# A change to a kernel

A Trainium2 kernel in Tile for eight cores. Each change is traced through the code before it is run; then its result is given, and at the end why.

## The inputs

From the reference program:

~~~python
D_MODEL = 1024
BATCH = 1
SEQ = 256
DEPTH = 1
N_MIXERS = 4
NORM_EPS = 1e-6
NEG_INF = -1e30
F32 = jnp.float32
MOBA_HEADS = 16
MOBA_HEAD_DIM = D_MODEL // MOBA_HEADS
MOBA_BLOCK = 256
MOBA_TOPK = 3
MOBA_Q_CHUNK = 16
RWKV_HEAD_DIM = 64
RWKV_HEADS = D_MODEL // RWKV_HEAD_DIM
RWKV_DECAY_LORA = 64
RWKV_AAA_LORA = 64
RWKV_GATE_LORA = 160
RWKV_GN_EPS = 64e-5
RWKV_N_MIX = 6
SSD_D_INNER = 2 * D_MODEL
SSD_HEAD_DIM = 64
SSD_HEADS = SSD_D_INNER // SSD_HEAD_DIM
SSD_GROUPS = 4
SSD_STATE = 128
SSD_CONV = 4
SSD_CHUNK = 128
SSD_CONV_DIM = SSD_D_INNER + 2 * SSD_GROUPS * SSD_STATE
SSD_IN_DIM = SSD_D_INNER + SSD_CONV_DIM + SSD_HEADS
SSD_NORM_EPS = 1e-5
CONF_KERNEL = 31
CONF_LN_EPS = 1e-5
D_FF = 2816
FFN_CONV = 3
kernel_name = 'hybrid_moba_rwkv7_ssd_conformer'
~~~

The reference program's inputs, by name, type and shape, before any split over the cores:

~~~text
x: bfloat16 [1, 256, 1024]
norm_mix: bfloat16 [1, 1024]
norm_ffn: bfloat16 [1, 1024]
norm_final: bfloat16 [1024]
ffn_w_up: bfloat16 [1, 1024, 5632]
ffn_conv_w: bfloat16 [1, 3, 5632]
ffn_conv_b: bfloat16 [1, 5632]
ffn_w_down: bfloat16 [1, 2816, 1024]
moba_w_qkv: bfloat16 [1, 1024, 3072]
moba_w_o: bfloat16 [1, 1024, 1024]
rwkv_mu: bfloat16 [0, 6, 1024]
rwkv_w_rkv: bfloat16 [0, 3, 1024, 1024]
rwkv_w0: bfloat16 [0, 1024]
rwkv_w1: bfloat16 [0, 1024, 64]
rwkv_w2: bfloat16 [0, 64, 1024]
rwkv_a0: bfloat16 [0, 1024]
rwkv_a1: bfloat16 [0, 1024, 64]
rwkv_a2: bfloat16 [0, 64, 1024]
rwkv_g1: bfloat16 [0, 1024, 160]
rwkv_g2: bfloat16 [0, 160, 1024]
rwkv_k_k: bfloat16 [0, 1024]
rwkv_k_a: bfloat16 [0, 1024]
rwkv_r_k: bfloat16 [0, 16, 64]
rwkv_gn_w: bfloat16 [0, 1024]
rwkv_gn_b: bfloat16 [0, 1024]
rwkv_w_o: bfloat16 [0, 1024, 1024]
ssd_w_in: bfloat16 [0, 1024, 5152]
ssd_conv_w: bfloat16 [0, 4, 3072]
ssd_conv_b: bfloat16 [0, 3072]
ssd_dt_bias: bfloat16 [0, 32]
ssd_a_log: bfloat16 [0, 32]
ssd_d: bfloat16 [0, 32]
ssd_norm_w: bfloat16 [0, 2048]
ssd_w_out: bfloat16 [0, 2048, 1024]
conf_w_pw1: bfloat16 [0, 1024, 2048]
conf_b_pw1: bfloat16 [0, 2048]
conf_dw_w: bfloat16 [0, 31, 1024]
conf_dw_b: bfloat16 [0, 1024]
conf_ln_w: bfloat16 [0, 1024]
conf_ln_b: bfloat16 [0, 1024]
conf_w_pw2: bfloat16 [0, 1024, 1024]
conf_b_pw2: bfloat16 [0, 1024]
~~~

## The kernel

This version passes the check below. Lines that stand in the diff are not repeated here, as marked.

~~~python
import concourse.bass as bass
from concourse import mybir
from concourse.masks import make_identity
RG = [list(range(8))]
BF = mybir.dt.bfloat16
F16 = mybir.dt.float16
F32 = mybir.dt.float32
# ... lines 8 to 17 stand in the diff
        "moba_w_o": (None, None, c8),
        "ffn_w_down": (None, c8, None),
    }
def kernel(tc, ins, outs):
    nc = tc.nc
    out = outs[0][0]
    x = ins["x"][0]
    wqkv = ins["moba_w_qkv"][0]
# ... lines 26 to 300 stand in the diff
~~~

## The check

Each version is built for the chip and then run in the instruction-level simulator with its race detector on. The run must end, and the outputs must be finite and agree with the reference within bounds. A version can fail by a data race, a semaphore race, a deadlock, NaN or inf, wrong values, a read of memory that it has not written, or a refusal by the build. The simulator fills memory that was never written with NaN and refuses most reads of bytes that still belong to an earlier tile. Tile gives a tile its slot at its first write; tiles of one tag take their slots in the order in which the code first writes them, while other ready work may be reordered; a deadlock over slots is found when the kernel is built. The race detector takes semaphore waits and drains, with what follows from them, as order. Queue order serves between TensorE's matmuls and transposes, except in the row-tile case below; on another engine it does not order a compute instruction's write after an earlier compute instruction's read, whatever the distance. It also counts as data races, when nothing orders them, two engines on one PSUM bank and 32-partition quadrant, reads included; two matmuls from different row tiles of one tiling mode into one bank and quadrant; and two Pool instructions in which different Q7 cores both read or both write the same 16 partitions, the cores being counted from each operand's start partition. A wait on an engine's compute instruction covers its earlier compute instructions. Most reads of SBUF or PSUM bytes last written under another tensor's name are refused, padding included.

## Change 1, to the kernel above

~~~diff
--- before.py
+++ after.py
@@ -8,10 +8,12 @@
 ALU = mybir.AluOpType
 AF = mybir.ActivationFunctionType
 AX = mybir.AxisListType
+ET = mybir.EngineType
 FT = [(0, 128), (128, 128), (256, 96)]
 FS = 352
 DFF = 2816
 EPS = 1e-6
+SEPS = 1024 * EPS
 def input_shard_spec():
     c8 = ("core_a", "core_b", "hbm")
     return {
@@ -26,275 +28,349 @@
     wo = ins["moba_w_o"][0]
     wup = ins["ffn_w_up"][0]
     wdn = ins["ffn_w_down"][0]
-    cw = ins["ffn_conv_w"][0]
-    cb = ins["ffn_conv_b"]
-    pid = nc.sync.partition_id()
+    cw = ins["ffn_conv_w"][0].rearrange("j (g f) -> (j g) f", g=2)
+    cb = ins["ffn_conv_b"][0].rearrange("(g f) -> g f", g=2)
     with tc.sbuf_pool(name="sb", bufs=1) as sb, tc.psum_pool(name="ps", bufs=1) as ps:
-        x_sb = sb.tile([128, 2, 1024], BF, name="x_sb")
-        for b in range(2):
-            nc.scalar.dma_start(out=x_sb[:, b, :], in_=x[b * 128:(b + 1) * 128, :])
-        rows = sb.tile([16, 128], BF, name="rows")
-        nc.scalar.dma_start(out=rows[0:8, :], in_=ins["norm_mix"][0].rearrange("(k p) -> k p", p=128))
-        nc.scalar.dma_start(out=rows[8:16, :], in_=ins["norm_ffn"][0].rearrange("(k p) -> k p", p=128))
-        w_sb = [sb.tile([128, 8, 128], BF, name=f"w{i}_sb") for i in range(3)]
-        for i in range(3):
-            nc.sync.dma_start(
-                out=w_sb[i][:],
-                in_=wqkv[:, bass.ds(pid * 128 + i * 1024, 128)].rearrange("(k p) e -> p k e", p=128))
-        xsl = sb.tile([128, 2, 128], BF, name="xsl")
-        nc.sync.dma_start(out=xsl[:], in_=x[:, bass.ds(pid * 128, 128)].rearrange("(b p) c -> p b c", p=128))
-        crow = sb.tile([8, FS], BF, name="crow")
-        nc.sync.dma_start(out=crow[0:3, :], in_=cw[:, bass.ds(pid * FS, FS)])
-        nc.sync.dma_start(out=crow[3:6, :], in_=cw[:, bass.ds(pid * FS + DFF, FS)])
-        nc.sync.dma_start(out=crow[6:7, :], in_=cb[:, bass.ds(pid * FS, FS)])
-        nc.sync.dma_start(out=crow[7:8, :], in_=cb[:, bass.ds(pid * FS + DFF, FS)])
-        wo_sb = sb.tile([128, 8, 128], BF, name="wo_sb")
-        nc.scalar.dma_start(out=wo_sb[:], in_=wo.rearrange("(k p) c -> p k c", p=128))
-        wup_sb = sb.tile([128, 8, 2, FS], BF, name="wup_sb")
-        for h in range(2):
-            for g in range(2):
+        oall = [sb.tile([128, 8, 128], BF, name=f"oall{b}") for b in range(2)]
+        xall = [sb.tile([128, 8, 128], BF, name=f"xall{b}") for b in range(2)]
+        sall = [sb.tile([128, 8, 1], F32, name=f"sall{b}") for b in range(2)]
+        rcv = [sb.tile([128, 1024], BF, name=f"rcv{b}") for b in range(2)]
+        yall = [sb.tile([64, 8, 256], BF, name=f"yall{b}") for b in range(2)]
+        shared = [t[:] for t in (*oall, *xall, *sall, *rcv, *yall)]
+        with tc.manual_schedule(engines={ET.PE, ET.Activation, ET.DVE, ET.Pool, ET.SP}), \
+                tc.collective(replica_groups=RG, shared_outs=shared, sems=10) as cc:
+            sems = list(cc.sems)
+            def gather(dst, src):
+                r = sems.pop()
+                inc = cc.remote_dma_broadcast_einops(dst, src, remote_sem=r, repeat="R p f -> S p R f")
+                cc.wait_inc(r, inc, acquire=[dst])
+            def alltoall(dst, src):
+                r = sems.pop()
+                inc = cc.remote_dma_broadcast_einops(dst, src, remote_sem=r, rearrange="R (S a) c -> S (R a) c")
+                cc.wait_inc(r, inc, acquire=[dst])
+            x_sb = sb.tile([128, 2, 1024], BF, name="x_sb")
+            for b in range(2):
+                nc.scalar.dma_start(out=x_sb[:, b, :], in_=x[b * 128:(b + 1) * 128, :])
+            rows = sb.tile([8, 128], BF, name="rows")
+            nc.sync.dma_start(out=rows[:], in_=ins["norm_mix"][0].rearrange("(k p) -> k p", p=128))
+            pid = nc.sync.partition_id()
+            w_sb = [sb.tile([128, 8, 128], BF, name=f"w{i}_sb") for i in range(3)]
+            for i in (1, 0, 2):
                 nc.sync.dma_start(
-                    out=wup_sb[:, 4 * h:4 * h + 4, g, :],
-                    in_=wup[512 * h:512 * h + 512, bass.ds(pid * FS + g * DFF, FS)].rearrange("(k p) e -> p k e", p=128))
-        wdn_sb = sb.tile([128, 3, 1024], BF, name="wdn_sb")
-        nc.scalar.dma_start(out=wdn_sb[:, 0:2, :], in_=wdn[0:256, :].rearrange("(t p) c -> p t c", p=128))
-        nc.scalar.dma_start(out=wdn_sb[0:96, 2, :], in_=wdn[256:352, :])
-        gf = sb.tile([64, 256], BF, name="gf")
-        for q in range(4):
-            nc.scalar.dma_start(
-                out=gf[q * 16:(q + 1) * 16, :],
-                in_=ins["norm_final"][q * 256:(q + 1) * 256].unsqueeze(0).broadcast_to([16, 256]))
-        identb = sb.tile([128, 128], BF, name="identb")
-        make_identity(nc, identb[:])
-        ident16 = sb.tile([128, 128], F16, name="ident16")
-        nc.vector.tensor_copy(ident16[:], identb[:])
-        identf = sb.tile([128, 128], F32, name="identf")
-        nc.vector.tensor_copy(identf[:], identb[:])
-        ident8 = sb.tile([128, 128], BF, name="ident8")
-        nc.vector.tensor_scalar(out=ident8[:], in0=identb[:], scalar1=0.125, scalar2=None, op0=ALU.mult)
-        onesb = sb.tile([128, 128], BF, name="onesb")
-        nc.vector.memset(onesb[:], 1.0)
-        mask = sb.tile([128, 3, 128], BF, name="mask")
-        nc.gpsimd.memset(mask[:], 0.0)
-        for j in (0, 2):
-            nc.gpsimd.affine_select(
-                out=mask[:, j, :], in_=mask[:, j, :], compare_op=ALU.is_ge, fill=-1e30,
-                base=0, pattern=[[-1, 128]], channel_multiplier=1)
-        zsel = sb.tile([128, 112], BF, name="zsel")
-        nc.vector.memset(zsel[:], 0.0)
-        with nc.allow_low_precision("one nonzero per sum"):
-            nc.vector.tensor_reduce(
-                out=zsel[:, 48:64], in_=identb[:].rearrange("p (r a) -> p a r", a=16), axis=AX.X, op=ALU.add)
-        msum = sb.tile([64, 4, 16], F32, name="msum")
-        for q in range(4):
-            nc.vector.tensor_reduce(
-                out=msum[:, q, :], in_=identf[0:64, 0:64].rearrange("p (r a) -> p a r", a=16), axis=AX.X, op=ALU.add)
-        half = sb.tile([128, 256], F32, name="half")
-        nc.vector.memset(half[:], -0.5)
-        junk = sb.tile([128, 2, 512], BF, name="junk")
-        ss = sb.tile([128, 2, 2], F32, name="ss")
-        ms = sb.tile([128, 2], F32, name="ms")
-        rs = sb.tile([128, 2], F32, name="rs")
-        xs = sb.tile([128, 2, 1024], F16, name="xs")
-        for b in range(2):
-            nc.scalar.activation(out=junk[:, 0, :], in_=x_sb[:, b, 0:512], func=AF.Square, accum_out=ss[:, b, 0:1])
-            nc.vector.scalar_tensor_tensor(
-                out=junk[:, 1, :], in0=x_sb[:, b, 512:1024], scalar=1.0, in1=x_sb[:, b, 512:1024],
-                op0=ALU.mult, op1=ALU.mult, accum_out=ss[:, b, 1:2])
-            nc.gpsimd.tensor_tensor(out=ms[:, b:b + 1], in0=ss[:, b, 0:1], in1=ss[:, b, 1:2], op=ALU.add)
-            nc.gpsimd.tensor_scalar(out=ms[:, b:b + 1], in0=ms[:, b:b + 1], scalar1=1.0 / 1024, scalar2=EPS,
+                    out=w_sb[i][:],
+                    in_=wqkv[:, bass.ds(pid * 128 + i * 1024, 128)].rearrange("(k p) e -> p k e", p=128))
+            wo_sb = sb.tile([128, 8, 128], BF, name="wo_sb")
+            nc.sync.dma_start(out=wo_sb[:], in_=wo.rearrange("(k p) c -> p k c", p=128))
+            xsl = sb.tile([128, 2, 128], BF, name="xsl")
+            nc.sync.dma_start(out=xsl[:], in_=x[:, bass.ds(pid * 128, 128)].rearrange("(b p) c -> p b c", p=128))
+            row2 = sb.tile([1, 128], BF, name="row2")
+            nc.sync.dma_start(out=row2[:], in_=ins["norm_ffn"][0:1, bass.ds(pid * 128, 128)])
+            crow = sb.tile([8, FS], BF, name="crow")
+            nc.sync.dma_start(out=crow[0:6, :], in_=cw[:, bass.ds(pid * FS, FS)])
+            nc.sync.dma_start(out=crow[6:8, :], in_=cb[:, bass.ds(pid * FS, FS)])
+            row3 = sb.tile([4, 256], BF, name="row3")
+            nc.sync.dma_start(out=row3[:], in_=ins["norm_final"].rearrange("(q f) -> q f", q=4))
+            wup_sb = sb.tile([128, 8, 2, FS], BF, name="wup_sb")
+            for h in range(2):
+                for g in range(2):
+                    nc.sync.dma_start(
+                        out=wup_sb[:, 4 * h:4 * h + 4, g, :],
+                        in_=wup[512 * h:512 * h + 512, bass.ds(pid * FS + g * DFF, FS)].rearrange("(k p) e -> p k e", p=128))
+            wdn_sb = sb.tile([128, 3, 1024], BF, name="wdn_sb")
+            nc.sync.dma_start(out=wdn_sb[:, 0:2, :], in_=wdn[0:256, :].rearrange("(t p) c -> p t c", p=128))
+            nc.sync.dma_start(out=wdn_sb[0:96, 2, :], in_=wdn[256:352, :])
+            dum = sb.tile([128, 512], BF, name="dum")
+            nc.vector.memset(dum[:], 0.0)
+            tiny = sb.tile([1, 8], F32, name="tiny")
+            nc.vector.memset(tiny[:], 0.0)
+            identb = sb.tile([128, 128], BF, name="identb")
+            make_identity(nc, identb[:])
+            mask = sb.tile([128, 3, 128], BF, name="mask")
+            nc.gpsimd.memset(mask[:], 0.0)
+            for j in (0, 2):
+                nc.gpsimd.affine_select(
+                    out=mask[:, j, :], in_=mask[:, j, :], compare_op=ALU.is_ge, fill=-1e30,
+                    base=0, pattern=[[-1, 128]], channel_multiplier=1)
+            nc.scalar.activation(out=tiny[:, 1:2], in_=tiny[:, 0:1], func=AF.Exp)
+            onesb = sb.tile([128, 1], BF, name="onesb")
+            nc.vector.memset(onesb[:], 1.0)
+            onesf = sb.tile([128, 128], F32, name="onesf")
+            nc.vector.memset(onesf[:], 1.0)
+            rsel = sb.tile([128, 1024], BF, name="rsel")
+            nc.vector.memset(rsel[:], 0.0)
+            ident16 = sb.tile([128, 128], F16, name="ident16")
+            nc.vector.tensor_copy(ident16[:], identb[:])
+            identf = sb.tile([128, 128], F32, name="identf")
+            nc.vector.tensor_copy(identf[:], identb[:])
+            def warm(n, tag, name, width=512):
+                d = ps.tile([128, 512], F32, name=name, tag=tag)
+                for _ in range(n):
+                    nc.tensor.matmul(d[:, 0:width], lhsT=dum[:, 0:128], rhs=dum[:, 0:width], start=True, stop=True)
+            warm(7, "p7", "wm0")
+            gp = ps.tile([128, 8], BF, name="gp", tag="p4")
+            nc.tensor.transpose(gp[:], rows[:], identb[0:8, 0:8])
+            gT = sb.tile([128, 8], F32, name="gT")
+            nc.vector.tensor_scalar(out=gT[:], in0=gp[:], scalar1=1.0 / 16, scalar2=None, op0=ALU.mult)
+            tps = [ps.tile([128, 2, 2, 128], BF, name=f"tp{kk}", tag=f"p{kk}") for kk in range(4)]
+            for b in range(2):
+                for k in range(8):
+                    nc.tensor.transpose(tps[k // 2][:, k % 2, b, :], x_sb[:, b, k * 128:(k + 1) * 128], identb[:])
+            junk = sb.tile([128, 2, 512], BF, name="junk")
+            ss = sb.tile([128, 2, 2], F32, name="ss")
+            ms = sb.tile([128, 2], F32, name="ms")
+            rs = sb.tile([128, 2], F32, name="rs")
+            for b in range(2):
+                nc.scalar.activation(out=junk[:, 0, :], in_=x_sb[:, b, 0:512], func=AF.Square, accum_out=ss[:, b, 0:1])
+                nc.vector.scalar_tensor_tensor(
+                    out=junk[:, 1, :], in0=x_sb[:, b, 512:1024], scalar=1.0, in1=x_sb[:, b, 512:1024],
+                    op0=ALU.mult, op1=ALU.mult, accum_out=ss[:, b, 1:2])
+            nc.vector.tensor_tensor(out=ms[:], in0=ss[:, :, 0], in1=ss[:, :, 1], op=ALU.add)
+            nc.gpsimd.tensor_scalar(out=ms[:], in0=ms[:], scalar1=2.0 ** -18, scalar2=SEPS * 2.0 ** -18,
                                     op0=ALU.mult, op1=ALU.add)
-            nc.gpsimd.tensor_tensor(out=rs[:, b:b + 1], in0=ms[:, b:b + 1], in1=half[:, 0:1], op=ALU.pow)
-            nc.vector.tensor_scalar(out=xs[:, b, :], in0=x_sb[:, b, :], scalar1=rs[:, b:b + 1], scalar2=None, op0=ALU.mult)
-        gp = ps.tile([128, 16], BF, name="gp", tag="misc")
-        nc.tensor.transpose(gp[:], rows[:], identb[0:16, 0:16])
-        gT = sb.tile([128, 16], F32, name="gT")
-        nc.vector.tensor_copy(gT[:], gp[:])
-        cp = ps.tile([128, 3, 8], BF, name="cp", tag="misc")
-        for t, (f0, fn) in enumerate(FT):
-            nc.tensor.transpose(cp[0:fn, t, :], crow[:, f0:f0 + fn], identb[0:8, 0:8])
-        cT = sb.tile([128, 3, 8], F32, name="cT")
-        nc.vector.tensor_copy(cT[:, 0:2, :], cp[:, 0:2, :])
-        nc.vector.tensor_copy(cT[0:96, 2, :], cp[0:96, 2, :])
-        hT = sb.tile([128, 8, 256], F16, name="hT")
-        for kk in range(4):
-            tp = ps.tile([128, 2, 2, 128], F16, name=f"tp{kk}", tag=f"t{kk % 2}")
-            for k2 in range(2):
-                for b in range(2):
-                    k = 2 * kk + k2
-                    nc.tensor.transpose(tp[:, k2, b, :], xs[:, b, k * 128:(k + 1) * 128], ident16[:])
-            for k2 in range(2):
-                k = 2 * kk + k2
-                src = tp[:, k2].rearrange("p b s -> p (b s)")
-                if k2 == 0:
+            nc.gpsimd.tensor_scalar(out=rs[:], in0=ms[:], scalar1=-0.5, scalar2=None, op0=ALU.pow)
+            hT = sb.tile([128, 8, 256], F16, name="hT")
+            dg = sb.tile([128, 2, 128], F32, name="dg")
+            for k in range(8):
+                src = tps[k // 2][:, k % 2].rearrange("p b s -> p (b s)")
+                if k % 2 == 0:
                     nc.scalar.activation(out=hT[:, k, :], in_=src, func=AF.Copy, scale=gT[:, k:k + 1])
                 else:
                     nc.vector.tensor_scalar(out=hT[:, k, :], in0=src, scalar1=gT[:, k:k + 1], scalar2=None, op0=ALU.mult)
-        qT = sb.tile([128, 256], F16, name="qT")
-        kT = sb.tile([128, 256], F16, name="kT")
-        v_sb = sb.tile([128, 2, 128], BF, name="v_sb")
-        qp = ps.tile([128, 256], F32, name="qp", tag="a0")
-        for k in range(8):
-            nc.tensor.matmul(qp[:], lhsT=w_sb[0][:, k, :], rhs=hT[:, k, :], start=k == 0, stop=k == 7)
-        nc.scalar.activation(out=qT[:], in_=qp[:], func=AF.Copy, scale=0.125)
-        kp = ps.tile([128, 256], F32, name="kp", tag="a1")
-        for k in range(8):
-            nc.tensor.matmul(kp[:], lhsT=w_sb[1][:, k, :], rhs=hT[:, k, :], start=k == 0, stop=k == 7)
-        nc.vector.tensor_copy(kT[:], kp[:])
-        P = sb.tile([128, 2, 2, 256], F16, name="P")
-        nm = sb.tile([128, 2, 2], F32, name="nm")
-        l = sb.tile([128, 2, 2], F32, name="l")
-        rl = sb.tile([128, 2, 2], F32, name="rl")
-        sps = []
-        for h in range(2):
-            hs = slice(64 * h, 64 * h + 64)
-            sp = ps.tile([128, 384], F32, name=f"sp{h}", tag=f"b{h}")
-            nc.tensor.matmul(sp[:], lhsT=identb[:], rhs=mask[:].rearrange("p j k -> p (j k)"), start=True, stop=True)
-            nc.tensor.matmul(sp[:, 0:128], lhsT=qT[hs, 0:128], rhs=kT[hs, 0:128], start=False, stop=True, skip_group_check=True)
-            nc.tensor.matmul(sp[:, 128:384], lhsT=qT[hs, 128:256], rhs=kT[hs, :], start=False, stop=True, skip_group_check=True)
-            sps.append(sp)
-        for h in range(2):
-            sp = sps[h]
-            for qb in range(2):
-                cols = slice(0, 128) if qb == 0 else slice(128, 384)
-                nk = 128 * (qb + 1)
-                nc.vector.tensor_reduce(out=nm[:, qb, h:h + 1], in_=sp[:, cols], axis=AX.X, op=ALU.max, negate=True)
-                nc.scalar.activation(out=P[:, qb, h, 0:nk], in_=sp[:, cols], func=AF.Exp,
-                                     bias=nm[:, qb, h:h + 1], accum_out=l[:, qb, h:h + 1])
-                nc.vector.reciprocal(out=rl[:, qb, h:h + 1], in_=l[:, qb, h:h + 1])
-                nc.vector.tensor_scalar(out=P[:, qb, h, 0:nk], in0=P[:, qb, h, 0:nk],
-                                        scalar1=rl[:, qb, h:h + 1], scalar2=None, op0=ALU.mult)
-        vp = ps.tile([128, 2, 128], F32, name="vp", tag="a0")
-        for b in range(2):
+                    if k == 5:
+                        for b in range(2):
+                            nc.vector.tensor_scalar(out=dg[:, b, :], in0=identf[:], scalar1=rs[:, b:b + 1], scalar2=None,
+                                                    op0=ALU.mult)
+            sps = [ps.tile([128, 384], F32, name=f"sp{h}", tag=f"p{h}") for h in range(2)]
+            kp = ps.tile([128, 256], F32, name="kp", tag="p5")
+            qp = ps.tile([128, 256], F32, name="qp", tag="p6")
+            rbp = ps.tile([128, 256], F32, name="rbp", tag="p4")
+            rb = sb.tile([128, 256], F32, name="rb")
+            qT = sb.tile([128, 256], F16, name="qT")
+            kT = sb.tile([128, 256], F16, name="kT")
+            v_sb = sb.tile([128, 2, 128], BF, name="v_sb")
             for k in range(8):
-                nc.tensor.matmul(vp[:, b, :], lhsT=hT[:, k, b * 128:(b + 1) * 128], rhs=w_sb[2][:, k, :],
-                                 start=k == 0, stop=k == 7)
-        nc.vector.tensor_copy(v_sb[:], vp[:])
-        PT = sb.tile([128, 2, 2, 256], BF, name="PT")
-        pt0 = ps.tile([128, 2, 128], F16, name="pt0", tag="t0")
-        for h in range(2):
-            nc.tensor.transpose(pt0[:, h, :], P[:, 0, h, 0:128], ident16[:])
-        nc.scalar.copy(PT[:, 0, :, 0:128], pt0[:])
-        pt1 = ps.tile([128, 2, 2, 128], F16, name="pt1", tag="t1")
-        for h in range(2):
-            for kb in range(2):
-                nc.tensor.transpose(pt1[:, kb, h, :], P[:, 1, h, kb * 128:(kb + 1) * 128], ident16[:])
-        nc.scalar.copy(PT[:, 0, :, 128:256], pt1[:, 0])
-        nc.vector.tensor_copy(PT[:, 1, :, 128:256], pt1[:, 1])
-        op = ps.tile([128, 256], F32, name="op", tag="a1")
-        for h in range(2):
-            hs = slice(64 * h, 64 * h + 64)
-            nc.tensor.matmul(op[hs, :], lhsT=v_sb[:, 0, hs], rhs=PT[:, 0, h, :], start=True, stop=True)
-            nc.tensor.matmul(op[hs, 128:256], lhsT=v_sb[:, 1, hs], rhs=PT[:, 1, h, 128:256], start=False, stop=True,
-                             skip_group_check=True)
-        oT = sb.tile([128, 256], BF, name="oT")
-        nc.vector.tensor_copy(oT[:], op[:])
-        oall = sb.tile([128, 8, 256], BF, name="oall")
-        with tc.collective(replica_groups=RG, shared_outs=[oall[:]], sems=1) as cc:
-            (r,) = cc.sems
-            inc = cc.remote_dma_broadcast_einops(oall[:], oT[:], remote_sem=r, repeat="R p f -> S p R f")
-            cc.wait_inc(r, inc, acquire=[oall[:]])
-        x1p = ps.tile([128, 256], F32, name="x1p", tag="a0")
-        for k in range(8):
-            nc.tensor.matmul(x1p[:], lhsT=wo_sb[:, k, :], rhs=oall[:, k, :], start=k == 0, stop=k == 7)
-        for b in range(2):
-            nc.tensor.matmul(x1p[:, b * 128:(b + 1) * 128], lhsT=xsl[:, b, :], rhs=identb[:], start=False, stop=True,
-                             skip_group_check=True)
-        x1T = sb.tile([128, 256], BF, name="x1T")
-        nc.vector.tensor_copy(x1T[:], x1p[:])
-        for k in range(8):
-            wk = wup_sb[:, k].rearrange("p g f -> p (g f)")
-            nc.vector.tensor_scalar(out=wk, in0=wk, scalar1=gT[:, 8 + k:9 + k], scalar2=None, op0=ALU.mult)
-        diag = sb.tile([128, 3, 6, 128], BF, name="diag")
-        for t, (f0, fn) in enumerate(FT):
-            for j in range(6):
-                nc.gpsimd.tensor_scalar(out=diag[0:fn, t, j, 0:fn], in0=identb[0:fn, 0:fn], scalar1=cT[0:fn, t, j:j + 1],
-                                        scalar2=None, op0=ALU.mult)
-        xall = sb.tile([128, 8, 256], BF, name="xall")
-        with tc.collective(replica_groups=RG, shared_outs=[xall[:]], sems=1) as cc:
-            (r,) = cc.sems
-            inc = cc.remote_dma_broadcast_einops(xall[:], x1T[:], remote_sem=r, repeat="R p f -> S p R f")
-            cc.wait_inc(r, inc, acquire=[xall[:]])
-        sq = sb.tile([128, 8, 256], BF, name="sq")
-        for i in range(4):
-            v = xall[:, 2 * i:2 * i + 2, :]
-            if i % 2 == 0:
-                nc.vector.tensor_tensor(out=sq[:, 2 * i:2 * i + 2, :], in0=v, in1=v, op=ALU.mult)
-            else:
-                nc.scalar.activation(out=sq[:, 2 * i:2 * i + 2, :], in_=v, func=AF.Square)
-        stp = ps.tile([128, 256], F32, name="stp", tag="misc")
-        for k in range(8):
-            nc.tensor.matmul(stp[:], lhsT=onesb[:], rhs=sq[:, k, :], start=k == 0, stop=k == 7)
-        rb = sb.tile([128, 256], F32, name="rb")
-        nc.vector.tensor_scalar(out=rb[:], in0=stp[:], scalar1=1.0 / 1024, scalar2=EPS, op0=ALU.mult, op1=ALU.add)
-        nc.gpsimd.tensor_tensor(out=rb[:], in0=rb[:], in1=half[:], op=ALU.pow)
-        u_sb = sb.tile([128, 3, 2, 258], BF, name="u_sb")
-        nc.gpsimd.memset(u_sb[:, :, :, 0:2], 0.0)
-        hid = sb.tile([128, 3, 256], BF, name="hid")
-        sg = sb.tile([128, 3, 256], F32, name="sg")
-        utags = ["t0", "t1", "b0", "b1", "a0", "a1"]
-        up_t = []
-        for t, (f0, fn) in enumerate(FT):
-            for g in range(2):
-                up = ps.tile([128, 256], F32, name=f"up{t}{g}", tag=utags[2 * t + g])
+                nc.tensor.matmul(kp[:], lhsT=w_sb[1][:, k, :], rhs=hT[:, k, :], start=k == 0, stop=k == 7)
+            nc.tensor.matmul(rbp[:], lhsT=onesf[:], rhs=dg[:].rearrange("p b s -> p (b s)"), start=True, stop=True)
+            nc.scalar.copy(rb[:], rbp[:])
+            nc.vector.tensor_tensor(out=kT[:], in0=kp[:], in1=rb[:], op=ALU.mult)
+            for h in range(2):
+                nc.tensor.matmul(sps[h][:], lhsT=identb[:], rhs=mask[:].rearrange("p j k -> p (j k)"), start=True, stop=True)
+            for k in range(8):
+                nc.tensor.matmul(qp[:], lhsT=w_sb[0][:, k, :], rhs=hT[:, k, :], start=k == 0, stop=k == 7)
+            nc.vector.scalar_tensor_tensor(out=qT[:], in0=qp[:], scalar=0.125, in1=rb[:], op0=ALU.mult, op1=ALU.mult)
+            for h in range(2):
+                hs = slice(64 * h, 64 * h + 64)
+                nc.tensor.matmul(sps[h][:, 0:128], lhsT=qT[hs, 0:128], rhs=kT[hs, 0:128], start=False, stop=True,
+                                 skip_group_check=True)
+                nc.tensor.matmul(sps[h][:, 128:384], lhsT=qT[hs, 128:256], rhs=kT[hs, :], start=False, stop=True,
+                                 skip_group_check=True)
+            vp = ps.tile([128, 2, 128], F32, name="vp", tag="p7")
+            for b in range(2):
                 for k in range(8):
-                    nc.tensor.matmul(up[0:fn, :], lhsT=wup_sb[:, k, g, f0:f0 + fn], rhs=xall[:, k, :],
+                    nc.tensor.matmul(vp[:, b, :], lhsT=hT[:, k, b * 128:(b + 1) * 128], rhs=w_sb[2][:, k, :],
                                      start=k == 0, stop=k == 7)
-                up_t.append(up)
-        for t, (f0, fn) in enumerate(FT):
-            for g in range(2):
-                nc.vector.tensor_tensor(out=u_sb[0:fn, t, g, 2:258], in0=up_t[2 * t + g][0:fn, :], in1=rb[0:fn, :], op=ALU.mult)
-            cv = []
-            for g in range(2):
-                c = ps.tile([128, 256], F32, name=f"cv{t}{g}", tag=["misc", "z"][g])
-                for j in range(3):
-                    nc.tensor.matmul(c[0:fn, :], lhsT=diag[0:fn, t, 3 * g + j, 0:fn], rhs=u_sb[0:fn, t, g, j:j + 256],
-                                     start=j == 0, stop=j == 2)
-                cv.append(c)
-            nc.scalar.activation(out=sg[0:fn, t, :], in_=cv[0][0:fn, :], func=AF.Silu, bias=cT[0:fn, t, 6:7])
-            nc.vector.scalar_tensor_tensor(out=hid[0:fn, t, :], in0=cv[1][0:fn, :], scalar=cT[0:fn, t, 7:8],
-                                           in1=sg[0:fn, t, :], op0=ALU.add, op1=ALU.mult)
-        yall = sb.tile([64, 2, 8, 256], BF, name="yall")
-        for b in range(2):
-            snd = sb.tile([128, 1024], BF, name=f"snd{b}")
-            dps = [ps.tile([128, 512], F32, name=f"dp{b}{n}", tag=["t0", "t1", "b0", "b1"][2 * b + n]) for n in range(2)]
-            bs = slice(b * 128, (b + 1) * 128)
-            for n in range(2):
-                nc.tensor.matmul(dps[n][:], lhsT=hid[:, 0, bs], rhs=wdn_sb[:, 0, n * 512:(n + 1) * 512], start=True, stop=True)
-            for k in range(8):
-                nc.tensor.matmul(dps[k // 4][:, (k % 4) * 128:(k % 4 + 1) * 128], lhsT=xall[:, k, bs], rhs=ident8[:],
-                                 start=False, stop=True, skip_group_check=True)
-            for t in (1, 2):
+            P = sb.tile([128, 2, 2, 256], F16, name="P")
+            nm = sb.tile([128, 2, 2], F32, name="nm")
+            l = sb.tile([128, 2, 2], F32, name="l")
+            rl = sb.tile([128, 2, 2], F32, name="rl")
+            PT = sb.tile([128, 3, 2, 128], BF, name="PT")
+            oT = [sb.tile([128, 128], BF, name=f"oT{b}") for b in range(2)]
+            cols = [slice(0, 128), slice(128, 384)]
+            units = [(0, 0), (0, 1), (1, 0), (1, 1)]
+            for i, (b, h) in enumerate(units):
+                nc.vector.tensor_reduce(out=nm[:, b, h:h + 1], in_=sps[h][:, cols[b]], axis=AX.X, op=ALU.max, negate=True)
+                nc.scalar.activation(out=P[:, b, h, 0:128 * (b + 1)], in_=sps[h][:, cols[b]], func=AF.Exp,
+                                     bias=nm[:, b, h:h + 1], accum_out=l[:, b, h:h + 1])
+                if i == 1:
+                    for bb in range(2):
+                        nc.vector.tensor_scalar(out=v_sb[:, bb, :], in0=vp[:, bb, :], scalar1=rs[:, bb:bb + 1], scalar2=None,
+                                                op0=ALU.mult)
+                if i == 0:
+                    continue
+                for bq, hq in ([units[i - 1]] if i < 3 else units[2:]):
+                    nk = 128 * (bq + 1)
+                    nc.vector.reciprocal(out=rl[:, bq, hq:hq + 1], in_=l[:, bq, hq:hq + 1])
+                    nc.vector.tensor_scalar(out=P[:, bq, hq, 0:nk], in0=P[:, bq, hq, 0:nk],
+                                            scalar1=rl[:, bq, hq:hq + 1], scalar2=None, op0=ALU.mult)
+            for b in range(2):
+                n = b + 1
+                pt = ps.tile([128, n, 2, 128], F16, name=f"pt{b}", tag=f"p{2 + b}")
+                for h in range(2):
+                    for kb in range(n):
+                        nc.tensor.transpose(pt[:, kb, h, :], P[:, b, h, kb * 128:(kb + 1) * 128], ident16[:])
+                    if b == 1:
+                        nc.vector.tensor_copy(PT[:, 1, h, :], pt[:, 0, h, :])
+                        nc.scalar.copy(PT[:, 2, h, :], pt[:, 1, h, :])
+                if b == 0:
+                    nc.vector.tensor_copy(PT[:, 0], pt[:, 0])
+                op = ps.tile([128, 128], F32, name=f"op{b}", tag=f"p{5 + b}")
+                for h in range(2):
+                    hs = slice(64 * h, 64 * h + 64)
+                    for kb in range(n):
+                        nc.tensor.matmul(op[hs, :], lhsT=v_sb[:, kb, hs], rhs=PT[:, b + kb, h, :], start=kb == 0, stop=kb == n - 1)
+                nc.vector.tensor_copy(oT[b][:], op[:])
+                gather(oall[b][:], oT[b][:])
+            nc.scalar.activation(out=tiny[:, 2:3], in_=tiny[:, 0:1], func=AF.Silu)
+            cp = ps.tile([128, 4, 8], BF, name="cp", tag="p4")
+            for t, (f0, fn) in enumerate(FT):
+                nc.tensor.transpose(cp[0:fn, t, :], crow[:, f0:f0 + fn], identb[0:8, 0:8])
+            nc.tensor.transpose(cp[:, 3, 0:1], row2[:], identb[0:1, 0:1])
+            cT = sb.tile([128, 4, 8], F32, name="cT")
+            nc.vector.tensor_copy(cT[:, 3, 0:1], cp[:, 3, 0:1])
+            nc.vector.tensor_copy(cT[:, 0:2, :], cp[:, 0:2, :])
+            nc.vector.tensor_copy(cT[0:96, 2, :], cp[0:96, 2, :])
+            pid_v = nc.vector.partition_id()
+            nc.vector.tensor_copy(rsel[:, bass.ds(pid_v * 128, 128)], identb[:])
+            diag = sb.tile([128, 3, 6, 128], BF, name="diag")
+            def diags(t):
                 fn = FT[t][1]
+                for j in range(6):
+                    nc.vector.tensor_scalar(out=diag[0:fn, t, j, 0:fn], in0=identb[0:fn, 0:fn], scalar1=cT[0:fn, t, j:j + 1],
+                                            scalar2=None, op0=ALU.mult)
+            diags(0)
+            x1T = [sb.tile([128, 128], BF, name=f"x1T{b}") for b in range(2)]
+            x1g = [sb.tile([128, 128], BF, name=f"x1g{b}") for b in range(2)]
+            sq = sb.tile([128, 2, 128], BF, name="sq")
+            s1 = [sb.tile([128, 1], F32, name=f"s1{b}") for b in range(2)]
+            warm(5, "p7", "wm1")
+            for b in range(2):
+                x1p = ps.tile([128, 128], F32, name=f"x1p{b}", tag=f"p{b}")
+                for k in range(8):
+                    nc.tensor.matmul(x1p[:], lhsT=wo_sb[:, k, :], rhs=oall[b][:, k, :], start=k == 0, stop=False)
+                nc.tensor.matmul(x1p[:], lhsT=xsl[:, b, :], rhs=identb[:], start=False, stop=True)
+                nc.vector.tensor_scalar(out=x1g[b][:], in0=x1p[:], scalar1=cT[:, 3, 0:1], scalar2=None, op0=ALU.mult)
+                gather(xall[b][:], x1g[b][:])
+                nc.scalar.activation(out=sq[:, b, :], in_=x1p[:], func=AF.Square)
+                s1p = ps.tile([128, 1], F32, name=f"s1p{b}", tag=f"p{2 + b}")
+                nc.tensor.matmul(s1p[:], lhsT=sq[:, b, :], rhs=onesb[:], start=True, stop=True)
+                nc.scalar.copy(s1[b][:], s1p[:])
+                gather(sall[b][:], s1[b][:])
+                nc.scalar.copy(x1T[b][:], x1p[:])
+            diags(1)
+            diags(2)
+            zsel = sb.tile([128, 112], BF, name="zsel")
+            nc.vector.memset(zsel[:], 0.0)
+            with nc.allow_low_precision("one nonzero per sum"):
+                nc.vector.tensor_reduce(
+                    out=zsel[:, 48:64], in_=identb[:].rearrange("p (r a) -> p a r", a=16), axis=AX.X, op=ALU.add)
+            esel = sb.tile([4, 4, 16], BF, name="esel")
+            nc.vector.tensor_copy(esel[:], identb[0:4, 0:4].unsqueeze(2).broadcast_to([4, 4, 16]))
+            msum = sb.tile([64, 4, 16], F32, name="msum")
+            nc.vector.tensor_reduce(out=msum[:, 0, :], in_=identf[0:64, 0:64].rearrange("p (r a) -> p a r", a=16),
+                                    axis=AX.X, op=ALU.add)
+            nc.vector.tensor_copy(msum[:, 1:4, :], msum[:, 0, :].unsqueeze(1).broadcast_to([64, 3, 16]))
+            gfp = ps.tile([64, 256], F32, name="gfp", tag="p4")
+            nc.tensor.matmul(gfp[:], lhsT=esel[:].rearrange("q r a -> q (r a)"), rhs=row3[:], start=True, stop=True)
+            gf = sb.tile([64, 256], F32, name="gf")
+            nc.scalar.activation(out=gf[:], in_=gfp[:], func=AF.Copy, scale=32.0)
+            u_sb = sb.tile([128, 3, 2, 258], BF, name="u_sb")
+            nc.vector.memset(u_sb[:, :, :, 0:2], 0.0)
+            hid = sb.tile([128, 3, 256], BF, name="hid")
+            sg = sb.tile([128, 3, 256], F32, name="sg")
+            rb2 = [sb.tile([128, 128], F32, name=f"rb2{b}") for b in range(2)]
+            dg2 = sb.tile([128, 2, 128], F32, name="dg2")
+            st = sb.tile([128, 2, 2], F32, name="st")
+            ups = {}
+            warm(5, "p7", "wm2")
+            def up(b, t):
+                f0, fn = FT[t]
+                u = ps.tile([128, 2, 128], F32, name=f"up{b}{t}", tag=f"p{t}")
+                for g in range(2):
+                    for k in range(8):
+                        nc.tensor.matmul(u[0:fn, g, :], lhsT=wup_sb[:, k, g, f0:f0 + fn], rhs=xall[b][:, k, :],
+                                         start=k == 0, stop=k == 7)
+                ups[b, t] = u
+            def stat(b):
+                nc.vector.tensor_reduce(out=st[:, b, 0:1], in_=sall[b][:, :, 0], axis=AX.X, op=ALU.add)
+                nc.gpsimd.tensor_scalar(out=st[:, b, 1:2], in0=st[:, b, 0:1], scalar1=SEPS, scalar2=-0.5, op0=ALU.add, op1=ALU.pow)
+                nc.vector.tensor_scalar(out=dg2[:, b, :], in0=identf[:], scalar1=st[:, b, 1:2], scalar2=32.0,
+                                        op0=ALU.mult, op1=ALU.mult)
+            def bcast(b):
+                rp = ps.tile([128, 128], F32, name=f"rp{b}", tag="p4")
+                nc.tensor.matmul(rp[:], lhsT=onesf[:], rhs=dg2[:, b, :], start=True, stop=True)
+                nc.scalar.copy(rb2[b][:], rp[:])
+            def evac(b, t):
+                fn = FT[t][1]
+                nc.vector.tensor_tensor(out=u_sb[0:fn, t, :, 2 + 128 * b:130 + 128 * b], in0=ups[b, t][0:fn],
+                                        in1=rb2[b][0:fn, :].unsqueeze(1).broadcast_to([fn, 2, 128]), op=ALU.mult)
+            def conv(b, t):
+                fn = FT[t][1]
+                bs = slice(128 * b, 128 * b + 128)
+                c = ps.tile([128, 2, 128], F32, name=f"cv{b}{t}", tag=["p3", "p7"][t % 2])
+                for g in range(2):
+                    for j in range(3):
+                        nc.tensor.matmul(c[0:fn, g, :], lhsT=diag[0:fn, t, 2 * j + g, 0:fn],
+                                         rhs=u_sb[0:fn, t, g, 128 * b + j:128 * b + j + 128], start=j == 0, stop=j == 2)
+                nc.scalar.activation(out=sg[0:fn, t, bs], in_=c[0:fn, 0, :], func=AF.Silu, bias=cT[0:fn, t, 6:7])
+                nc.vector.scalar_tensor_tensor(out=hid[0:fn, t, bs], in0=c[0:fn, 1, :], scalar=cT[0:fn, t, 7:8],
+                                               in1=sg[0:fn, t, bs], op0=ALU.add, op1=ALU.mult)
+            dps = {}
+            def res(b):
+                dps[b] = [ps.tile([128, 512], F32, name=f"dp{b}{n}", tag=f"p{5 + n}") for n in range(2)]
                 for n in range(2):
-                    nc.tensor.matmul(dps[n][:], lhsT=hid[0:fn, t, bs], rhs=wdn_sb[0:fn, t, n * 512:(n + 1) * 512],
-                                     start=False, stop=True, skip_group_check=True)
-            nc.scalar.copy(snd[:, 0:512], dps[0][:])
-            nc.vector.tensor_copy(snd[:, 512:1024], dps[1][:])
-            rcv = sb.tile([128, 1024], BF, name=f"rcv{b}")
-            with tc.collective(replica_groups=RG, shared_outs=[rcv[:]], sems=1) as cc:
-                (r,) = cc.sems
-                inc = cc.remote_dma_broadcast_einops(rcv[:], snd[:], remote_sem=r, rearrange="R (S a) c -> S (R a) c")
-                cc.wait_inc(r, inc, acquire=[rcv[:]])
-            yp = ps.tile([64, 256], F32, name=f"yp{b}", tag=f"a{b}")
-            for q in range(4):
-                nc.tensor.matmul(yp[:], lhsT=zsel[:, 48 - 16 * q:112 - 16 * q], rhs=rcv[:, q * 256:(q + 1) * 256],
-                                 start=q == 0, stop=q == 3)
-            yj = sb.tile([64, 256], F32, name=f"yj{b}")
-            ys = sb.tile([64, 3], F32, name=f"ys{b}")
-            nc.scalar.activation(out=yj[:], in_=yp[:], func=AF.Square, accum_out=ys[:, 0:1])
-            tp = ps.tile([64, 1], F32, name=f"tot{b}", tag=["misc", "z"][b])
-            nc.tensor.matmul(tp[:], lhsT=msum[:].rearrange("p q a -> p (q a)"), rhs=ys[:, 0:1], start=True, stop=True)
-            nc.vector.tensor_scalar(out=ys[:, 1:2], in0=tp[:], scalar1=1.0 / 1024, scalar2=EPS, op0=ALU.mult, op1=ALU.add)
-            nc.gpsimd.tensor_tensor(out=ys[:, 2:3], in0=ys[:, 1:2], in1=half[0:64, 0:1], op=ALU.pow)
-            yo = sb.tile([64, 256], BF, name=f"yo{b}")
-            nc.vector.scalar_tensor_tensor(out=yo[:], in0=yp[:], scalar=ys[:, 2:3], in1=gf[:], op0=ALU.mult, op1=ALU.mult)
-            with tc.collective(replica_groups=RG, shared_outs=[yall[:, b]], sems=1) as cc:
-                (r,) = cc.sems
-                inc = cc.remote_dma_broadcast_einops(yall[:, b], yo[:], remote_sem=r, repeat="R p f -> S p R f")
-                cc.wait_inc(r, inc, acquire=[yall[:, b]])
-            for q in range(4):
-                eng = nc.sync if q % 2 == 0 else nc.scalar
-                eng.dma_start(
-                    out=out[b * 128:(b + 1) * 128, q * 256:(q + 1) * 256].rearrange("(r a) f -> a r f", a=16),
-                    in_=yall[q * 16:(q + 1) * 16, b])
+                    nc.tensor.matmul(dps[b][n][:], lhsT=x1T[b][:], rhs=rsel[:, n * 512:(n + 1) * 512], start=True, stop=False)
+            def down(b):
+                snd = sb.tile([128, 1024], BF, name=f"snd{b}")
+                for t, (f0, fn) in enumerate(FT):
+                    for n in range(2):
+                        nc.tensor.matmul(dps[b][n][:], lhsT=hid[0:fn, t, 128 * b:128 * b + 128],
+                                         rhs=wdn_sb[0:fn, t, n * 512:(n + 1) * 512], start=False, stop=t == 2)
+                nc.scalar.copy(snd[:, 0:512], dps[b][0][:])
+                nc.vector.tensor_copy(snd[:, 512:1024], dps[b][1][:])
+                alltoall(rcv[b][:], snd[:])
+            yps, yss = {}, {}
+            def fsum(b):
+                yp = ps.tile([64, 256], F32, name=f"yp{b}", tag=["p0", "p1"][b])
+                for q in range(4):
+                    nc.tensor.matmul(yp[:], lhsT=zsel[:, 48 - 16 * q:112 - 16 * q], rhs=rcv[b][:, q * 256:(q + 1) * 256],
+                                     start=q == 0, stop=q == 3)
+                yj = sb.tile([64, 256], F32, name=f"yj{b}")
+                ys = sb.tile([64, 2], F32, name=f"ys{b}")
+                nc.scalar.activation(out=yj[:], in_=yp[:], func=AF.Square, accum_out=ys[:, 0:1])
+                yps[b], yss[b] = yp, ys
+            def fnorm(b):
+                yp, ys = yps[b], yss[b]
+                tp = ps.tile([64, 1], F32, name=f"tot{b}", tag="p4")
+                nc.tensor.matmul(tp[:], lhsT=msum[:].rearrange("p q a -> p (q a)"), rhs=ys[:, 0:1], start=True, stop=True)
+                nc.gpsimd.tensor_scalar(out=ys[:, 1:2], in0=tp[:], scalar1=SEPS, scalar2=-0.5, op0=ALU.add, op1=ALU.pow)
+                yo = sb.tile([64, 256], BF, name=f"yo{b}")
+                nc.vector.scalar_tensor_tensor(out=yo[:], in0=yp[:], scalar=ys[:, 1:2], in1=gf[:], op0=ALU.mult, op1=ALU.mult)
+                gather(yall[b][:], yo[:])
+            def store(b):
+                for q in range(4):
+                    eng = nc.sync if q % 2 == 0 or b == 0 else nc.scalar
+                    eng.dma_start(
+                        out=out[b * 128:(b + 1) * 128, q * 256:(q + 1) * 256].rearrange("(r a) f -> a r f", a=16),
+                        in_=yall[b][q * 16:(q + 1) * 16])
+            stat(0)
+            up(0, 0)
+            bcast(0)
+            up(0, 1)
+            evac(0, 0)
+            up(0, 2)
+            evac(0, 1)
+            conv(0, 0)
+            evac(0, 2)
+            stat(1)
+            up(1, 0)
+            conv(0, 1)
+            bcast(1)
+            conv(0, 2)
+            evac(1, 0)
+            res(0)
+            down(0)
+            up(1, 1)
+            evac(1, 1)
+            up(1, 2)
+            evac(1, 2)
+            conv(1, 0)
+            conv(1, 1)
+            conv(1, 2)
+            res(1)
+            fsum(0)
+            fnorm(0)
+            down(1)
+            store(0)
+            fsum(1)
+            fnorm(1)
+            store(1)
~~~

### Trace

1. The hunks in the diff's order.
   - Constants: `ET` and `SEPS = 1024 * EPS` are added.
   - Inputs: `cw` becomes `[(j g), f]`, 6 rows, and `cb` becomes 2 rows. `crow[0:6]` and `crow[6:8]` replace four loads.
   - Frame: one `tc.manual_schedule` over five engines and one `tc.collective` with `sems=10` replace the separate collectives. `gather` and `alltoall` pop semaphores.
   - Warm-up: `dum`, `tiny`, `warm` are added. PSUM tags become `p0` to `p7`.
   - First norm: x is transposed unscaled, and the row factor `rs` is applied later through `dg`, `rbp`, `rb` and on `v_sb`.
   - Attention: split per token half, with `pt{b}` and `op{b}`, and gathers of `oall[b]`.
   - x1: `x1g`, `x1T`, `s1`, with gathers of `xall[b]` and `sall[b]`. The residual comes through `rsel`.
   - FFN: `up`, `stat`, `bcast`, `evac`, `conv`, `res`, `down` per half.
   - Final norm: `fsum`, `fnorm`, `store`.

2. Semaphores. `gather` is called for `oall` twice, `xall` twice, `sall` twice and `yall` twice, which is 8. `alltoall` is called for `rcv` twice. The total is 10 against `sems=10`, and each pop yields a semaphore used by one transfer only. The tenth pop empties the list exactly, so no wait shares a count.

3. Does `crow` match `diag`? With `"j (g f) -> (j g) f"`, g=2, row 2j+g holds tap j of half g. `conv` takes `diag[0:fn, t, 2 * j + g, 0:fn]`. Tap 0: rows 0 and 1; tap 2: rows 4 and 5. Biases sit at rows 6 and 7, and `conv` reads `cT[0:fn, t, 6:7]` and `7:8`. The indices agree.

4. Scales. `ms` is (ss + SEPS)·2^-18, and power -0.5 gives 512/sqrt(ss + 1024·eps) = 16/rms. `gT` carries 1/16, so the product is g/rms. k and q receive it through `rb`, and v through `scalar1=rs[:, bb:bb + 1]`. In `stat`, 32/sqrt(ss + SEPS) is 1/rms. In `fnorm`, the factor 32 is in `gf`. The arithmetic closes.

5. The `rbp` broadcast: `onesf` is [128,128] and `dg` is a diagonal of `rs` per half, so column s of every row is rs[s]. The output is 256 fp32, 1 KiB, within a bank. `dg` is written at k == 5 on VectorE after `rs`, and read by the later matmul.

6. PSUM tags. There are eight tags with one buffer each; the largest tiles are `dp` and `wm` at [128,512] fp32, 2 KiB, one bank. Eight banks hold them. Reuse by hand: `sp0` on `p0` follows `tp0`, whose readers are the hT copies; the mask matmul comes after the kp matmuls, which need all hT slices anyway. `up00` on `p0` follows `x1p0`, and `up10` follows `up00`, read by `evac(0, 0)` earlier in the code. `yp0` on `p0` follows `up10`, read by `evac(1, 0)`. `tot0` on `p4` follows `rp1`, read by a ScalarE copy issued before. Could a tile need a slot whose reader comes later on a queue behind it? `cv00` on `p3` follows `s1p1`, read by the copy to `s1[1]`, earlier. `dp00` on `p5` follows `op0`, earlier. `cv01` on `p7` follows `wm2`, which has no readers. No backward wait appears.

7. Accumulation groups. In `sps[h]`, the mask matmul with `start=True` covers 384 columns, and later matmuls have `start=False`. Between them the qp matmuls go to `p6`, another bank, so the bits remain. In `up`, g=0 ends before g=1 starts with `start=True`, which clears bits but not data, and g=0 has no further matmul. `op` has h=0 on partitions 0 to 63 and h=1 on 64 to 127, which are different quadrants. In `res`, `start=True` opens all 512 columns and `down` adds with `start=False`. `conv(0, ...)` uses `p3` and `p7`, not `p5`/`p6`.

8. First reads. `cT[0:96, 2, :]` reads only rows written with fn=96. `cp[:, 3, 0:1]` is the written column. `u_sb` columns 0 and 1 are zeroed, and half 1 reads columns 128 to 257, of which 128 and 129 come from `evac(0, t)`. `rsel` is zeroed, then the identity goes at `pid_v * 128`. `x1T` is written before `res`. Every one has a writer under its own name.

9. Engine legality of the operands of the GpSimd `tensor_scalar` calls, each in turn. `nc.gpsimd.tensor_scalar(out=ms[:], in0=ms[:], ...)`: SBUF. The `rs` line: SBUF to SBUF. In `stat`, `in0=st[:, b, 0:1]` with `out=st[:, b, 1:2]`: SBUF. In `fnorm`: `nc.gpsimd.tensor_scalar(out=ys[:, 1:2], in0=tp[:], scalar1=SEPS, scalar2=-0.5, ...)`, where `tp = ps.tile([64, 1], F32, name=f"tot{b}", tag="p4")`. The pool `ps` is `tc.psum_pool`, so `tp` is in PSUM. Is there an evacuation between the matmul and this read? The removed code had `nc.vector.tensor_scalar(out=ys[:, 1:2], in0=tp[:], ...)`, with GpSimd reading `ys[:, 1:2]` and `half[0:64, 0:1]`. The new version drops that VectorE step. The call names `nc.gpsimd` explicitly, so no engine choice can move it to VectorE. The Trainium skill's page "PSUM — Partial Sum Buffer" states that GpSimd has no PSUM port and that any GpSimd operation with a PSUM operand fails the back end's verifier. `fnorm` is called for both halves, so the instruction is always present.

10. The remaining places. The `store` DMAs read SBUF `yall[b]`. The gathers send SBUF tiles: `s1[b]`, `x1g[b]`, `yo`, `snd`, and `oT[b]`. VectorE operations with two tensors take at most one from PSUM: `kT` is `kp` with `rb` in SBUF, `hid` is `c` with `sg`, and `yo` is `yp` with `gf`. These are legal.

11. Weighing. Semaphore counts, tap order, scales, bank reuse and first writes all close. The GpSimd read of `tp` is certain on every schedule and is met before any simulation, since it is an operand that the hardware does not allow. The forecast is a refusal by the build at `fnorm`.

Verdict before the run: the build refuses it (chance of passing: 3 in 100).

### Result

The version was refused by the build.

~~~text
AssertionError: tensor_scalar on nc.gpsimd: op0=pow and op1=bypass must each be one of bypass, add, subtract, mult, max, min, is_equal, is_gt, is_ge, is_le, is_lt, the Pool engine's TENSOR_SCALAR op set (neuron-cc: NCC_IXCG966 "Instruction engine check failed (Pool)"; a bit-vector op pair is a Vector-engine-only form there, NCC_IBIR766). not_equal and the bit-vector ops run on nc.vector.tensor_scalar; divide, pow, mod and abs_max on neither engine's tensor_scalar
~~~

## Trying a fix

The message rejects `op0=pow` with `op1=bypass` in a Pool `tensor_scalar`. That is the new `rs` line, `scalar1=-0.5, scalar2=None, op0=ALU.pow`, reached before step 9's `fnorm` read. The old code took its powers with `nc.gpsimd.tensor_tensor` against `half`, filled with -0.5; the change deleted `half`. `stat` and `fnorm` repeat the slip with `op1=ALU.pow`, and `fnorm` also reads PSUM tile `tp` on Pool, as step 9 found. The message bars `pow` from VectorE's `tensor_scalar` too, so changing engine would not help. A repair can supply a tensor exponent and split both fused pairs: addition first, then a Pool `tensor_tensor` power. In `fnorm` the addition can run on VectorE, which may read PSUM and puts the sum in SBUF for Pool.

~~~diff
--- before.py
+++ after.py
@@ -84,4 +84,6 @@
             tiny = sb.tile([1, 8], F32, name="tiny")
             nc.vector.memset(tiny[:], 0.0)
+            half = sb.tile([128, 2], F32, name="half")
+            nc.vector.memset(half[:], -0.5)
             identb = sb.tile([128, 128], BF, name="identb")
             make_identity(nc, identb[:])
@@ -128,5 +130,5 @@
             nc.gpsimd.tensor_scalar(out=ms[:], in0=ms[:], scalar1=2.0 ** -18, scalar2=SEPS * 2.0 ** -18,
                                     op0=ALU.mult, op1=ALU.add)
-            nc.gpsimd.tensor_scalar(out=rs[:], in0=ms[:], scalar1=-0.5, scalar2=None, op0=ALU.pow)
+            nc.gpsimd.tensor_tensor(out=rs[:], in0=ms[:], in1=half[:], op=ALU.pow)
             hT = sb.tile([128, 8, 256], F16, name="hT")
             dg = sb.tile([128, 2, 128], F32, name="dg")
@@ -283,5 +285,6 @@
             def stat(b):
                 nc.vector.tensor_reduce(out=st[:, b, 0:1], in_=sall[b][:, :, 0], axis=AX.X, op=ALU.add)
-                nc.gpsimd.tensor_scalar(out=st[:, b, 1:2], in0=st[:, b, 0:1], scalar1=SEPS, scalar2=-0.5, op0=ALU.add, op1=ALU.pow)
+                nc.gpsimd.tensor_scalar(out=st[:, b, 1:2], in0=st[:, b, 0:1], scalar1=SEPS, scalar2=None, op0=ALU.add)
+                nc.gpsimd.tensor_tensor(out=st[:, b, 1:2], in0=st[:, b, 1:2], in1=half[:, 0:1], op=ALU.pow)
                 nc.vector.tensor_scalar(out=dg2[:, b, :], in0=identf[:], scalar1=st[:, b, 1:2], scalar2=32.0,
                                         op0=ALU.mult, op1=ALU.mult)
@@ -333,5 +336,6 @@
                 tp = ps.tile([64, 1], F32, name=f"tot{b}", tag="p4")
                 nc.tensor.matmul(tp[:], lhsT=msum[:].rearrange("p q a -> p (q a)"), rhs=ys[:, 0:1], start=True, stop=True)
-                nc.gpsimd.tensor_scalar(out=ys[:, 1:2], in0=tp[:], scalar1=SEPS, scalar2=-0.5, op0=ALU.add, op1=ALU.pow)
+                nc.vector.tensor_scalar(out=ys[:, 1:2], in0=tp[:], scalar1=SEPS, scalar2=None, op0=ALU.add)
+                nc.gpsimd.tensor_tensor(out=ys[:, 1:2], in0=ys[:, 1:2], in1=half[0:64, 0:1], op=ALU.pow)
                 yo = sb.tile([64, 256], BF, name=f"yo{b}")
                 nc.vector.scalar_tensor_tensor(out=yo[:], in0=yp[:], scalar=ys[:, 1:2], in1=gf[:], op0=ALU.mult, op1=ALU.mult)
~~~

All three powers return to the `tensor_tensor` form that the passing kernel used, with every Pool operand in SBUF starting at partition 0. The arithmetic of the trace is kept. `half` adds 8 bytes of data per partition and is written once, early. The in-place powers touch the same elements they read. The remaining risk is a second fault that the build's early stop hid in the large rewrite, such as the manual schedule or the shared collective. Chance of passing: 82 in 100.

The patched version passed the check.

The run confirms that the build accepts the three powers as `tensor_tensor` and that outputs and order hold in the simulator; the patched version was not run on a chip. The patch cures the fault and gives up only the fused pairs: `stat` and `fnorm` each need one instruction more, and `fnorm` passes from VectorE to Pool. No run tested the `stat` or `fnorm` hunk alone. That both are needed rests on the message, which bars `pow` from `op1` as well as from `op0`.

## Why change 1 failed

The rule comes from the message: pow is outside the Pool engine's TENSOR_SCALAR set, and it belongs to neither engine's `tensor_scalar`. Before the change the lines were protected by their form: Pool's `tensor_scalar` did only a multiply and an add, and each power had a tensor exponent. In the final norm, VectorE's step on `tp` also kept PSUM away from Pool.

On a chip. The build refuses this version, so no program exists and nothing reaches a chip.

The trace in hindsight. The build did refuse, but by another cause than the one forecast: the operation set, not the PSUM operand. Step 9 was decisive and passed over the fault. It closes "the `rs` line" with "SBUF to SBUF" and `stat` with "SBUF", testing the memory only. Its finding on `in0=tp[:]` is a real second fault by the PSUM page, and the patched version lacks it, since VectorE now reads `tp`; as a separate refusal it was not run. Step 11 is right that a refusal comes before any simulation, but "a refusal by the build at `fnorm`" is false: the refusal comes at the `rs` line, which stands earlier in the code. The ten semaphores in step 2 recount correctly. The results alone do not settle the other steps.

To carry over. When a change folds a `tensor_tensor` power into `tensor_scalar` on Pool, check each of op0 and op1 against that engine's operation set as well as the memory of the operands.
